# Norm gain multiplied in at the end of each sublayer, weight split of unit 1 and squares re-ordered on the Scalar engine, final norm shared by two engines, TensorE warm-up matmuls

A Trainium2 kernel in raw Bass, reviewed for correctness before it was run.

## The reference

~~~python
import jax, jax.numpy as jnp
from jax import lax
import numpy as np
D_MODEL = 1024
BATCH = 1
SEQ = 256
DEPTH = 2
ATT_HEADS = 8
ATT_HEAD_DIM = 64
ATT_WIDTH = ATT_HEADS * ATT_HEAD_DIM
MLSTM_HEADS = 4
MLSTM_HEAD_DIM = 128
MLSTM_WIDTH = MLSTM_HEADS * MLSTM_HEAD_DIM
CONV_WIDTH = 4
GMLP_GROUPS = 4
GMLP_GROUP_DIM = 128
GMLP_WIDTH = GMLP_GROUPS * GMLP_GROUP_DIM
CHUNK = 128
D_FF = 2816
FFN_RES = 0.5
N_BRANCH = 3
EPS = 1e-6
SPLITS = (3 * ATT_WIDTH, ATT_HEADS,
          2 * MLSTM_WIDTH, MLSTM_WIDTH, MLSTM_HEADS, MLSTM_HEADS, MLSTM_WIDTH,
          2 * GMLP_WIDTH, N_BRANCH * D_MODEL)
D_IN = 3 * ATT_WIDTH + ATT_HEADS + 3 * MLSTM_WIDTH + 2 * MLSTM_HEADS + MLSTM_WIDTH + 2 * GMLP_WIDTH + N_BRANCH * D_MODEL
kernel_name = 'hybrid_fox_mlstm_gmlp_macaron'
def rmsnorm(x, g):
    xf = x.astype(jnp.float32)
    y = xf * lax.rsqrt(jnp.mean(xf * xf, axis=-1, keepdims=True) + EPS)
    return (y * g.astype(jnp.float32)).astype(x.dtype)
def swiglu(h, w_gate, w_up, w_down):
    return (jax.nn.silu(h @ w_gate) * (h @ w_up)) @ w_down
def causal_depthwise_conv(x, w):
    return lax.conv_general_dilated(
        x, w[:, None, :].astype(x.dtype), window_strides=(1,),
        padding=[(CONV_WIDTH - 1, 0)], dimension_numbers=('NWC', 'WIO', 'NWC'),
        feature_group_count=x.shape[-1])
def forgetting_attention(q, k, v, f_pre):
    B, S, H, Dh = q.shape
    nblk = S // CHUNK
    logf = jax.nn.log_sigmoid(f_pre.astype(jnp.float32))
    c = jnp.transpose(jnp.cumsum(logf, axis=1), (0, 2, 1))
    q_blocks = q.reshape(B, nblk, CHUNK, H, Dh).transpose(1, 0, 3, 2, 4)
    c_blocks = c.reshape(B, H, nblk, CHUNK).transpose(2, 0, 1, 3)
    kpos = jnp.arange(S)
    scale = Dh ** -0.5
    def one_block(args):
        blk, qb, cb = args
        s = jnp.einsum('bhqd,bkhd->bhqk', qb, k, preferred_element_type=jnp.float32) * scale
        s = s + cb[..., :, None] - c[..., None, :]
        qpos = blk * CHUNK + jnp.arange(CHUNK)
        s = jnp.where(kpos[None, :] <= qpos[:, None], s, -jnp.inf)
        p = jax.nn.softmax(s, axis=-1)
        return jnp.einsum('bhqk,bkhd->bqhd', p.astype(v.dtype), v)
    out = lax.map(one_block, (jnp.arange(nblk), q_blocks, c_blocks))
    return out.transpose(1, 0, 2, 3, 4).reshape(B, S, H * Dh)
def mlstm_chunkwise(q, k, v, i_pre, f_pre):
    B, S, H, Dh = q.shape
    nc = S // CHUNK
    f32 = jnp.float32
    def to_chunks(a):
        a = a.astype(f32).reshape((B, nc, CHUNK, H) + a.shape[3:])
        return jnp.moveaxis(a, (1, 3), (0, 2))
    qc = to_chunks(q) * (Dh ** -0.5)
    kc = to_chunks(k)
    vc = to_chunks(v)
    lfc = to_chunks(jax.nn.log_sigmoid(f_pre.astype(f32)))
    lic = to_chunks(i_pre)
    causal = jnp.tril(jnp.ones((CHUNK, CHUNK), dtype=bool))
    def step(carry, inp):
        C, n, m = carry
        qb, kb, vb, lf, li = inp
        b = jnp.cumsum(lf, axis=-1)
        a = b + m[..., None]
        dmat = jnp.where(causal, b[..., :, None] - b[..., None, :] + li[..., None, :], -jnp.inf)
        m_t = jnp.maximum(a, jnp.max(dmat, axis=-1))
        w_intra = jnp.exp(dmat - m_t[..., None])
        w_inter = jnp.exp(a - m_t)
        qk = jnp.einsum('bhtd,bhsd->bhts', qb, kb) * w_intra
        num = jnp.einsum('bhts,bhsv->bhtv', qk, vb) + w_inter[..., None] * jnp.einsum('bhvd,bhtd->bhtv', C, qb)
        den = jnp.sum(qk, axis=-1) + w_inter * jnp.einsum('bhd,bhtd->bht', n, qb)
        h = num / jnp.maximum(jnp.abs(den), jnp.exp(-m_t))[..., None]
        bL = b[..., -1]
        g = bL[..., None] - b + li
        m_new = jnp.maximum(bL + m, jnp.max(g, axis=-1))
        w_s = jnp.exp(g - m_new[..., None])
        decay = jnp.exp(bL + m - m_new)
        C_new = decay[..., None, None] * C + jnp.einsum('bhs,bhsv,bhsd->bhvd', w_s, vb, kb)
        n_new = decay[..., None] * n + jnp.einsum('bhs,bhsd->bhd', w_s, kb)
        return (C_new, n_new, m_new), h
    init = (jnp.zeros((B, H, Dh, Dh), f32), jnp.zeros((B, H, Dh), f32), jnp.zeros((B, H), f32))
    _, hs = lax.scan(step, init, (qc, kc, vc, lfc, lic))
    return jnp.moveaxis(hs, (0, 2), (1, 3)).reshape(B, S, H, Dh)
def chunked_spatial_gating(u, v, w_s, b_s):
    B, S, _ = v.shape
    nc = S // CHUNK
    vc = v.reshape(B, nc, CHUNK, GMLP_GROUPS, GMLP_GROUP_DIM)
    w = jnp.where(jnp.tril(jnp.ones((CHUNK, CHUNK), dtype=bool)), w_s, 0.0).astype(v.dtype)
    mixed = jnp.einsum('gts,bcsgd->bctgd', w, vc) + b_s.T.astype(v.dtype)[None, None, :, :, None]
    return u * mixed.reshape(B, S, GMLP_WIDTH)
def token_mixer(h, w_in, b_f_att, b_i_ml, b_f_ml, conv_ml, norm_ml_head, norm_gmlp,
                w_spatial, b_spatial, w_br_att, w_br_ml, w_br_gmlp, w_out):
    B, S, _ = h.shape
    split_points = [int(p) for p in np.cumsum(SPLITS)[:-1]]
    proj = h @ w_in
    att_qkv, att_f, ml_qk, ml_v, ml_i, ml_f, ml_o, gm_uv, gates = jnp.split(proj, split_points, axis=-1)
    q_a, k_a, v_a = [t.reshape(B, S, ATT_HEADS, ATT_HEAD_DIM) for t in jnp.split(att_qkv, 3, axis=-1)]
    y_att = forgetting_attention(q_a, k_a, v_a, att_f + b_f_att)
    qk_m = jax.nn.silu(causal_depthwise_conv(ml_qk, conv_ml))
    q_m, k_m = [t.reshape(B, S, MLSTM_HEADS, MLSTM_HEAD_DIM) for t in jnp.split(qk_m, 2, axis=-1)]
    v_m = ml_v.reshape(B, S, MLSTM_HEADS, MLSTM_HEAD_DIM)
    h_m = mlstm_chunkwise(q_m, k_m, v_m, ml_i + b_i_ml, ml_f + b_f_ml)
    h_m = rmsnorm(h_m, norm_ml_head.reshape(MLSTM_HEADS, MLSTM_HEAD_DIM)).reshape(B, S, MLSTM_WIDTH)
    y_ml = jax.nn.sigmoid(ml_o) * h_m.astype(h.dtype)
    u_c, v_c = jnp.split(jax.nn.gelu(gm_uv), 2, axis=-1)
    y_gm = chunked_spatial_gating(u_c, rmsnorm(v_c, norm_gmlp), w_spatial, b_spatial)
    g = jax.nn.sigmoid(gates).reshape(B, S, N_BRANCH, D_MODEL)
    merged = (g[:, :, 0] * (y_att @ w_br_att)
              + g[:, :, 1] * (y_ml @ w_br_ml)
              + g[:, :, 2] * (y_gm @ w_br_gmlp))
    return merged @ w_out
def setup_inputs(seed: int = 0) -> dict:
    key = jax.random.key(seed)
    ks = jax.random.split(key, 25)
    f32 = jnp.float32
    def nrm(k, shape, scale):
        return jax.random.normal(k, shape, f32) * scale
    def gain(k, shape):
        return 1.0 + 0.02 * jax.random.normal(k, shape, f32)
    out_scale = (2 * DEPTH) ** -0.5
    return {
        'x': nrm(ks[0], (BATCH, SEQ, D_MODEL), 1.0),
        'norm_ffn1': gain(ks[1], (DEPTH, D_MODEL)),
        'ffn1_gate': nrm(ks[2], (DEPTH, D_MODEL, D_FF), D_MODEL ** -0.5),
        'ffn1_up': nrm(ks[3], (DEPTH, D_MODEL, D_FF), D_MODEL ** -0.5),
        'ffn1_down': nrm(ks[4], (DEPTH, D_FF, D_MODEL), D_FF ** -0.5 * out_scale),
        'norm_mix': gain(ks[5], (DEPTH, D_MODEL)),
        'w_in': nrm(ks[6], (DEPTH, D_MODEL, D_IN), D_MODEL ** -0.5),
        'b_f_att': jnp.linspace(1.0, 5.0, ATT_HEADS, dtype=f32)[None, :] + nrm(ks[7], (DEPTH, ATT_HEADS), 0.1),
        'b_i_ml': nrm(ks[8], (DEPTH, MLSTM_HEADS), 0.1),
        'b_f_ml': jnp.linspace(3.0, 6.0, MLSTM_HEADS, dtype=f32)[None, :] + nrm(ks[9], (DEPTH, MLSTM_HEADS), 0.1),
        'conv_ml': nrm(ks[10], (DEPTH, CONV_WIDTH, 2 * MLSTM_WIDTH), CONV_WIDTH ** -0.5),
        'norm_ml_head': gain(ks[11], (DEPTH, MLSTM_WIDTH)),
        'norm_gmlp': gain(ks[12], (DEPTH, GMLP_WIDTH)),
        'w_spatial': nrm(ks[13], (DEPTH, GMLP_GROUPS, CHUNK, CHUNK), CHUNK ** -0.5),
        'b_spatial': 1.0 + nrm(ks[14], (DEPTH, GMLP_GROUPS, CHUNK), 0.1),
        'w_br_att': nrm(ks[15], (DEPTH, ATT_WIDTH, D_MODEL), ATT_WIDTH ** -0.5),
        'w_br_ml': nrm(ks[16], (DEPTH, MLSTM_WIDTH, D_MODEL), MLSTM_WIDTH ** -0.5),
        'w_br_gmlp': nrm(ks[17], (DEPTH, GMLP_WIDTH, D_MODEL), GMLP_WIDTH ** -0.5),
        'w_out': nrm(ks[18], (DEPTH, D_MODEL, D_MODEL), D_MODEL ** -0.5 * out_scale),
        'norm_ffn2': gain(ks[19], (DEPTH, D_MODEL)),
        'ffn2_gate': nrm(ks[20], (DEPTH, D_MODEL, D_FF), D_MODEL ** -0.5),
        'ffn2_up': nrm(ks[21], (DEPTH, D_MODEL, D_FF), D_MODEL ** -0.5),
        'ffn2_down': nrm(ks[22], (DEPTH, D_FF, D_MODEL), D_FF ** -0.5 * out_scale),
        'norm_final': gain(ks[23], (D_MODEL,)),
    }
def reference(x, norm_ffn1, ffn1_gate, ffn1_up, ffn1_down, norm_mix, w_in, b_f_att, b_i_ml, b_f_ml,
              conv_ml, norm_ml_head, norm_gmlp, w_spatial, b_spatial, w_br_att, w_br_ml, w_br_gmlp,
              w_out, norm_ffn2, ffn2_gate, ffn2_up, ffn2_down, norm_final):
    for l in range(DEPTH):
        x = x + FFN_RES * swiglu(rmsnorm(x, norm_ffn1[l]), ffn1_gate[l], ffn1_up[l], ffn1_down[l])
        x = x + token_mixer(rmsnorm(x, norm_mix[l]), w_in[l], b_f_att[l], b_i_ml[l], b_f_ml[l],
                            conv_ml[l], norm_ml_head[l], norm_gmlp[l], w_spatial[l], b_spatial[l],
                            w_br_att[l], w_br_ml[l], w_br_gmlp[l], w_out[l])
        x = x + FFN_RES * swiglu(rmsnorm(x, norm_ffn2[l]), ffn2_gate[l], ffn2_up[l], ffn2_down[l])
    return rmsnorm(x, norm_final)
_drawn_inputs = setup_inputs
def setup_inputs(seed=0):
    import zlib
    import numpy as np
    out = dict(_drawn_inputs(seed))
    spreads = {}
    factors = {'norm_ffn1': 8.0,
     'norm_mix': 4.808,
     'b_i_ml': 64.0,
     'norm_ml_head': 64.0,
     'norm_gmlp': 27.357,
     'norm_ffn2': 8.0,
     'norm_final': 8.4,
     'b_spatial': 3.741}
    for name, (base, spread) in spreads.items():
        noise = np.random.default_rng([zlib.crc32(name.encode()), seed]).standard_normal(out[name].shape)
        drawn = base * np.exp(spread * noise) if base else spread * noise
        out[name] = __import__('jax').numpy.asarray(drawn.astype(out[name].dtype))
    for name, factor in factors.items():
        out[name] = (out[name] * factor).astype(out[name].dtype)
    return out
~~~

## The kernel before

This version passed the check below.

Parts that the change does not touch are left out, as marked.

~~~python
from contextlib import ExitStack
import concourse.bass as bass
from concourse import mybir
F32 = mybir.dt.float32
F32R = mybir.dt.float32r
BF16 = mybir.dt.bfloat16
ALU = mybir.AluOpType
ACT = mybir.ActivationFunctionType
AX = mybir.AxisListType
P = 128
EPS = 1e-6
NEG = -1e30
RING = 3
LOAD_INC = 96
class Chain:
    def __init__(self, engine, sem, layer, per_layer):
        self.engine, self.sem, self.n, self.per_layer = engine, sem, 0, per_layer
        self.base = layer * per_layer
    def __call__(self, instruction):
        instruction.then_inc(self.sem, 1)
        self.n += 1
        self.engine.wait_ge(self.sem, self.base + self.n)
    def end(self):
        assert self.n == self.per_layer, (self.n, self.per_layer)
def trunk(nc, x, norm_ffn1, ffn1_gate, ffn1_up, ffn1_down, norm_mix, w_in, b_f_att, b_i_ml, b_f_ml,
          conv_ml, norm_ml_head, norm_gmlp, w_spatial, b_spatial, w_br_att, w_br_ml, w_br_gmlp,
          w_out, norm_ffn2, ffn2_gate, ffn2_up, ffn2_down, norm_final, out):
    DEPTH, D, DFF = ffn1_gate.shape
    S = x.shape[1]
    NT = S // P
    KD = D // P
    AH = b_f_att.shape[1]
    MH = b_i_ml.shape[1]
    AW, MW = w_br_att.shape[1], w_br_ml.shape[1]
    DH = AW // AH
    NTAP = conv_ml.shape[1]
    CB = 512
    WB = 256
    NB = DFF // WB
    NGATE = 3 * D // CB
    MF, MI, AF = 0, 32, 64
    SMALL = AF + AH
    GROUP = 3 * CB + AH
    assert NT == 2 and KD == 8 and AW == MW == CB and AH == 2 * MH and DH == 64 and GROUP == 3 * CB + 2 * MH
    FFN_UNITS = 3 * NB
    U_SMALL = FFN_UNITS
    U_WI = U_SMALL + 2
    U_GATE = U_WI + 18
    U_BR = U_GATE + 2 * NGATE
    U_OUT = U_BR + 6
    U_FFN2 = U_OUT + 4
    UNITS = U_FFN2 + FFN_UNITS
    assert UNITS % RING == 0 and FFN_UNITS % RING == 0 and U_FFN2 % RING == 0
    ATT_SCALE = DH ** -0.5
    ML_SCALE = float(P) ** -0.5
    TURN_BANKS, MERGED_BANKS = (4, 6), (2, 4)
    PROWS = 2 * MH + NTAP * KD
    with ExitStack() as ctx:
        def sb(name, shape, dt=F32):
            return ctx.enter_context(nc.sbuf_tensor(name, shape, dt))
        def sem(name):
            return ctx.enter_context(nc.semaphore(name))
        ps = ctx.enter_context(nc.psum_tensor("ps", [P, 8, 512], F32))
# ... lines 64 to 121 left out
        squared = gates[:, 3:5].rearrange("p b t n -> p b (t n)")
        ssq, rstd = tiny[:, 0:2], tiny[:, 2:4]
        mhalf, eps_col = tiny[:, 4:5], tiny[:, 5:6]
        inv_width = {D: tiny[:, 6:7], CB: tiny[:, 7:8], P: tiny[:, 8:9]}
# ... lines 126 to 132 left out
        m_prev = tiny[0:MH, 80:81]
        li_row = r_row[:, S:2 * S]
        dtmp, half_rstd = tiny[:, 84:88], tiny[:, 88:90]
        diag = gates[:, 5, 0, 0:S].rearrange("p (t n) -> p t n", t=NT)
        x_loaded, par_loaded, gain_loaded = sem("x_loaded"), sem("par_loaded"), sem("gain_loaded")
        raw_loaded = [sem(f"raw_loaded{i}") for i in range(RING)]
        bias_cleared = sem("bias_cleared")
        const_ready, masks_ready = sem("const_ready"), sem("masks_ready")
        par_turned, wsT_copied, wsT_ready = sem("par_turned"), sem("wsT_copied"), sem("wsT_ready")
        hi_ready = sem("hi_ready")
        lo_ready = sem("lo_ready")
        unit_done = sem("unit_done")
        x_ready, ssq_ready, rstd_ready, xhat_ready = sem("x_ready"), sem("ssq_ready"), sem("rstd_ready"), sem("xhat_ready")
        ones_ready = sem("ones_ready")
        xT_turned, xT_hi_ready, xT_lo_ready = sem("xT_turned"), sem("xT_hi_ready"), sem("xT_lo_ready")
        acc_done = sem("acc_done")
        gu0_done, silu_done, h_ready = sem("gu0_done"), sem("silu_done"), sem("h_ready")
        hT_turned, hT_hi_ready, hT_lo_ready = sem("hT_turned"), sem("hT_hi_ready"), sem("hT_lo_ready")
        feat_evac, tok_evac = sem("feat_evac"), sem("tok_evac")
        diag_ready, rstd_row_done, rstd_row_ready = sem("diag_ready"), sem("rstd_row_done"), sem("rstd_row_ready")
        gate0_done, gate_evac = sem("gate0_done"), sem("gate_evac")
        br_done, br_evac, merged_ready = sem("br_done"), sem("br_evac"), sem("merged_ready")
        dve_chain, act_chain, pool_chain = sem("dve_chain"), sem("act_chain"), sem("pool_chain")
        gelu_v_done, gelu_u_done, gssq_ready, grstd_ready, vhat_ready = (
            sem("gelu_v_done"), sem("gelu_u_done"), sem("gssq_ready"), sem("grstd_ready"), sem("vhat_ready"))
# ... lines 158 to 176 left out
        def _(sp):
            def at(ap, layer):
                return ap[bass.ds(layer, 1)]
            def load(layer, j, slot, parts, turn=0):
                sp.wait_ge(lo_ready, UNITS * layer + j + RING * turn + 1)
                for dst, src in parts:
                    sp.dma_start(dst, src).then_inc(raw_loaded[slot], LOAD_INC // len(parts))
            def gate_up(layer, j, slot, wg, wu, half, t, turn=0):
                dst = w_raw[:, slot, :].rearrange("p (k n) -> p k n", k=4)
# ... lines 186 to 202 left out
            def load_gain(n, row):
                sp.wait_ge(xhat_ready, 4 * n)
                sp.dma_start(gain[:, :], row.partition_broadcast(P)).then_inc(gain_loaded, 16)
            def w_in_block(layer, j, slot, col, half, turn=0):
                dst = w_raw[:, slot, :].rearrange("p (k n) -> p k n", k=4)
# ... lines 208 to 213 left out
            for t in range(NT):
                sp.dma_start(xs[:, t, :], x[0, t * P:(t + 1) * P, :]).then_inc(x_loaded, 16)
            with sp.Fori(0, DEPTH, 1) as l:
                sp.wait_ge(lo_ready, UNITS * l + 1)
                sp.dma_start(gain[:, :], at(norm_ffn1, l).rearrange("o n -> (o n)").partition_broadcast(P)).then_inc(gain_loaded, 16)
                def parameters():
                    small = [(prow[0:MH, :], at(norm_ml_head, l).rearrange("o (c p) -> (o c) p", p=P)),
# ... lines 221 to 225 left out
                    for r, v in ((AF, b_f_att), (MI, b_i_ml), (MF, b_f_ml)):
                        small.append((lb[r:r + v.shape[1], :], at(v, l).rearrange("o h -> h o")))
                    sp.wait_ge(bias_cleared, 1)
                    with nc.allow_non_contiguous_dma(reason="a bias per head"):
                        for dst, src in small:
                            sp.dma_start(dst, src).then_inc(par_loaded, 16)
                ffn_loads(l, 0, ffn1_gate, ffn1_up, ffn1_down, parameters,
                          lambda: load_gain(3 * l + 1, at(norm_mix, l).rearrange("o n -> (o n)")))
                for half in range(2):
                    j = U_SMALL + half
                    dst = w_raw[:, j % RING, 0:4 * SMALL].rearrange("p (k n) -> p k n", k=4)
                    src = at(w_in, l).rearrange("o (k p) n -> p (o k) n", p=P)[:, 4 * half:4 * half + 4, :]
                    ca, cm = 3 * CB, GROUP + 3 * CB
                    with nc.allow_non_contiguous_dma(reason="16 gate columns"):
                        load(l, j, j % RING, [(dst[:, :, AF:AF + AH], src[:, :, ca:ca + AH]),
                                              (dst[:, :, MF:MF + MH], src[:, :, cm + MH:cm + 2 * MH]),
                                              (dst[:, :, MI:MI + MH], src[:, :, cm:cm + MH])])
                with sp.Fori(0, 3, 1) as g:
                    for c in range(6):
                        w_in_block(l, U_WI + c, (U_WI + c) % RING, g * GROUP + (c // 2) * CB, c % 2, 2 * g)
                for b in range(2 * NGATE):
                    w_in_block(l, U_GATE + b, (U_GATE + b) % RING, 2 * GROUP + 3 * CB + (b // 2) * CB, b % 2)
                for r, w in enumerate((w_br_gmlp, w_br_ml, w_br_att)):
                    for a in range(2):
                        rows256(l, U_BR + 2 * r + a, (U_BR + 2 * r + a) % RING, w, a)
                load_gain(3 * l + 2, at(norm_ffn2, l).rearrange("o n -> (o n)"))
                for a in range(4):
                    rows256(l, U_OUT + a, (U_OUT + a) % RING, w_out, a)
                ffn_loads(l, U_FFN2, ffn2_gate, ffn2_up, ffn2_down, lambda: None, lambda: None)
            load_gain(3 * DEPTH, norm_final)
            for j in range(2):
                sp.wait_ge(lo_ready, UNITS * DEPTH + j + 1)
                src = ffn1_gate[0, j * P:(j + 1) * P, 0:2048]
                for k in range(2):
                    sp.dma_start(w_raw[:, j, k * 1024:(k + 1) * 1024], src[:, k * 1024:(k + 1) * 1024]).then_inc(raw_loaded[j], LOAD_INC // 2)
            for j in range(2):
                sp.wait_ge(raw_loaded[j], LOAD_INC * (UNITS * DEPTH // RING + 1))
            for t in range(NT):
                sp.wait_ge(xhat_ready, 4 * 3 * DEPTH + 2 * t + 2)
                sp.dma_start(out[0, t * P:(t + 1) * P, :], xhat[:, t, :]).then_inc(out_stored, 16)
            sp.wait_ge(out_stored, 16 * NT)
        @block.gpsimd
        def _(pool):
            steps = [0]
            def chain(ins):
                ins.then_inc(pool_chain, 1)
                steps[0] += 1
                pool.wait_ge(pool_chain, steps[0])
            nc.gpsimd.memset(lb[:, :], 0.0).then_inc(bias_cleared, 1)
            chain(nc.gpsimd.memset(ident[:, :], 0.0))
            chain(nc.gpsimd.affine_select(out=ident[:, :], in_=ident[:, :], compare_op=ALU.not_equal, fill=1.0,
                                          base=0, pattern=[[-1, P]], channel_multiplier=1))
            nc.gpsimd.memset(zeros16[:, :], 0.0).then_inc(const_ready, 1)
            chain(nc.gpsimd.memset(mhalf, -0.5))
            chain(nc.gpsimd.memset(eps_col, EPS))
            for width, col in inv_width.items():
                chain(nc.gpsimd.memset(col, 1.0 / width))
            def inv_root(order, dst, src, width, ready):
                shape = [P, src.shape[1]]
                order(nc.gpsimd.tensor_tensor(src, src, inv_width[width].to_broadcast(shape), ALU.mult))
                order(nc.gpsimd.tensor_tensor(src, src, eps_col.to_broadcast(shape), ALU.add))
                nc.gpsimd.tensor_tensor(dst, src, mhalf.to_broadcast(shape), ALU.pow).then_inc(ready, 1)
            def norm(order, n):
                for t in range(NT):
# ... lines 290 to 321 left out
        def _(act):
            def split(layer, j, turn=0, width=2048):
                slot = j % RING
                act.wait_ge(raw_loaded[slot], LOAD_INC * (UNITS // RING * layer + j // RING + turn + 1))
                act.wait_ge(unit_done, UNITS * layer + j + RING * turn + 1)
                nc.scalar.copy(w_hi[:, slot, 0:width], w_raw[:, slot, 0:width]).then_inc(hi_ready, 1)
            def pe_has(layer, j, turn=0):
                act.wait_ge(unit_done, UNITS * layer + j + RING * turn + RING + 1)
            def turn_in(group, banks=TURN_BANKS, parts=range(4)):
                for i in parts:
# ... lines 332 to 334 left out
                    nc.scalar.copy(xT_hi[:, 4 * q:4 * q + 4, t * P:(t + 1) * P], src).then_inc(xT_hi_ready, 1)
            def squares(n, tiles=(0, 1)):
                for t in tiles:
                    act.wait_ge(x_ready, 2 * n + t + 1)
                    nc.scalar.activation(squared[:, t, :], xs[:, t, :], ACT.Square,
                                         accum_out=ssq[:, t:t + 1]).then_inc(ssq_ready, 1)
            def silus(layer, call, b, t):
                act.wait_ge(gu0_done, NB * call + t + 1)
                nc.scalar.activation(silu[:, 0, :], ps[:, 4, 0:WB], ACT.Silu, scale=rstd[:, 0:1]).then_inc(silu_done, 1)
            def silu1():
                nc.scalar.activation(silu[:, 1, :], ps[:, 5, 0:WB], ACT.Silu, scale=rstd[:, 1:2]).then_inc(silu_done, 1)
            def hT(call, t, last=0):
                act.wait_ge(hT_turned, NB * call + t + 1)
                nc.scalar.copy(hT_hi[last], ps[:, 6 + last, :].rearrange("p (k n) -> p k n", k=2)).then_inc(hT_hi_ready, 1)
            def ffn(l, call, b, n, next_width=2048):
                split(l, b + RING)
                act.wait_ge(rstd_ready, 2 * n + 2)
                silus(l, call, b, 0)
                pe_has(l, b + 1)
                silu1()
                split(l, b + 1 + RING)
                def block(t):
                    hT(call, t - 1)
                    split(l, b + 2, t)
                    silus(l, call, b, t)
                    pe_has(l, b, t)
                    silu1()
                with act.Fori(1, NB - 1, 1) as t:
                    block(t)
                    split(l, b + 3, t)
                    split(l, b + 4, t)
                block(NB - 1)
                hT(call, NB - 1, 1)
                split(l, b + FFN_UNITS, 0, next_width)
                split(l, b + FFN_UNITS + 1, 0, next_width)
            act.sem_inc(tok_evac, 1)
            for j in range(2):
                split(0, j)
            with act.Fori(0, DEPTH, 1) as l:
                order = Chain(act, act_chain, l, 4)
                squares(3 * l, [0])
                turn_in(4 * l)
                squares(3 * l, [1])
                split(l, 2)
                ffn(l, 2 * l, 0, 3 * l, 4 * SMALL)
                squares(3 * l + 1)
                turn_in(4 * l + 1)
                split(l, FFN_UNITS - 1 + RING)
                act.wait_ge(rstd_ready, 2 * (3 * l + 1) + 2)
                order(nc.scalar.mul(half_rstd, rstd, 0.5))
                def projection(g):
                    pe_has(l, U_WI + 5, 2 * g)
                    for t in range(NT):
                        ins = nc.scalar.activation(tokv[:, g, t, :], ps[:, 4 + t, :], ACT.Copy, scale=rstd[:, t:t + 1])
                    ins.then_inc(tok_evac, 1)
                def gate_tile(b, t):
                    nc.scalar.activation(gates[:, b, t, :], ps[:, 4 + t, :], ACT.Tanh, scale=half_rstd[:, t:t + 1]).then_inc(gate_evac, 1)
                def step(s, work):
                    if U_GATE <= s < U_BR and (s - U_GATE) % 2:
# ... lines 394 to 400 left out
                    if U_WI <= s < U_GATE and (s - U_WI) % 6 == 5:
                        projection((s - U_WI) // 6)
                    split(l, s + RING)
                    work()
                def gm_gelu_u():
# ... lines 406 to 417 left out
                def log1p():
                    act.wait_ge(z_ready, l + 1)
                    rows = ls_rows[0:SMALL, :]
                    order(nc.scalar.activation(rows, z_rows[0:SMALL, :], ACT.Abs))
                    nc.scalar.activation(rows, rows, ACT.Exp, scale=-1.0).then_inc(expz_ready, 1)
                    act.wait_ge(exp1_ready, l + 1)
                    nc.scalar.activation(rows, rows, ACT.Ln).then_inc(lnz_ready, 1)
# ... lines 425 to 430 left out
                def ml_out_gate():
                    act.wait_ge(feat_evac, 6 * l + 7)
                    order(nc.scalar.activation(so, so, ACT.Tanh, scale=0.5))
                    nc.scalar.activation(so, so, ACT.Copy, scale=0.5, bias=0.5).then_inc(so_ready, 1)
                def ml_decay():
                    act.wait_ge(decay_done, l + 1)
# ... lines 437 to 474 left out
                for i in range(U_OUT - U_SMALL - 1):
                    step(U_SMALL + i, lambda i=i: [f() for f in work.get(i, [])])
                turn_in(4 * l + 2, MERGED_BANKS)
                for j in range(U_OUT - 1, U_OUT + 3):
                    split(l, j + RING)
                squares(3 * l + 2, [0])
                turn_in(4 * l + 3)
                squares(3 * l + 2, [1])
                split(l, U_FFN2 - 1 + RING)
                ffn(l, 2 * l + 1, U_FFN2, 3 * l + 2)
                order.end()
            squares(3 * DEPTH)
        @block.vector
        def _(dve):
            dve.sem_inc(lo_ready, RING)
            def split(layer, j, turn=0, width=2048):
                slot = j % RING
                dve.wait_ge(hi_ready, UNITS * layer + j + RING * turn + 1)
                nc.vector.tensor_tensor(w_lo[:, slot, 0:width], w_raw[:, slot, 0:width],
                                        w_hi[:, slot, 0:width].bitcast(F32), ALU.subtract).then_inc(lo_ready, 1)
            def pe_has(layer, j, turn=0):
                dve.wait_ge(unit_done, UNITS * layer + j + RING * turn + RING + 1)
            def residual(l, n, last_unit, t, q):
                if 2 * t + q < 3:
                    dve.wait_ge(acc_done, 3 * (n - 1) + 2 * t + q + 1)
                else:
                    pe_has(l, last_unit)
                sl = slice(512 * q, 512 * q + 512)
                ins = nc.vector.scalar_tensor_tensor(out=xs[:, t, sl], in0=ps[:, 2 * t + q, :], scalar=0.5, in1=xs[:, t, sl],
                                                     op0=ALU.mult, op1=ALU.add)
                if q == 1:
                    ins.then_inc(x_ready, 1)
            def have_x(n, t):
                dve.wait_ge(x_ready, 2 * n + t + 1)
            def gained(t, q):
                sl = slice(512 * q, 512 * q + 512)
                nc.vector.tensor_tensor(xhat[:, t, sl], xs[:, t, sl], gain[:, sl], ALU.mult).then_inc(xhat_ready, 1)
            def normed(n, t, q):
                dve.wait_ge(rstd_ready, 2 * n + t + 1)
                sl = slice(512 * q, 512 * q + 512)
                nc.vector.scalar_tensor_tensor(out=xhat[:, t, sl], in0=xs[:, t, sl], scalar=rstd[:, t:t + 1],
                                               in1=gain[:, sl], op0=ALU.mult, op1=ALU.mult).then_inc(xhat_ready, 1)
            def have_gain(n):
                dve.wait_ge(gain_loaded, 16 * (n + 1))
            def lo_in(group, i, banks=TURN_BANKS):
                t, q = i // 2, i % 2
                dve.wait_ge(xT_hi_ready, 4 * group + i + 1)
                src = ps[:, banks[t] + q, :].rearrange("p (c n) -> p c n", c=4)
                sl = (slice(None), slice(4 * q, 4 * q + 4), slice(t * P, (t + 1) * P))
                nc.vector.tensor_tensor(xT_lo[sl], src, xT_hi[sl].bitcast(F32), ALU.subtract).then_inc(xT_lo_ready, 1)
            def hidden(call, t):
                for i in range(NT):
                    dve.wait_ge(silu_done, 2 * NB * call + 2 * t + i + 1)
                    nc.vector.scalar_tensor_tensor(out=h[:, i, :], in0=ps[:, 4 + i, WB:2 * WB], scalar=rstd[:, i:i + 1],
                                                   in1=silu[:, i, :], op0=ALU.mult, op1=ALU.mult).then_inc(h_ready, 1)
            def hT(call, t, last=0):
                dve.wait_ge(hT_hi_ready, NB * call + t + 1)
                nc.vector.tensor_tensor(hT_lo[last], ps[:, 6 + last, :].rearrange("p (k n) -> p k n", k=2),
                                        hT_hi[last].bitcast(F32), ALU.subtract).then_inc(hT_lo_ready, 1)
            def ffn(l, call, b, next_width=2048):
                split(l, b + RING)
                hidden(call, 0)
                split(l, b + 1 + RING)
                def block(t):
                    hT(call, t - 1)
                    split(l, b + 2, t)
                    hidden(call, t)
                with dve.Fori(1, NB - 1, 1) as t:
                    block(t)
                    split(l, b + 3, t)
                    split(l, b + 4, t)
                block(NB - 1)
                hT(call, NB - 1, 1)
                split(l, b + FFN_UNITS, 0, next_width)
            dve.wait_ge(x_loaded, 32)
            dve.sem_inc(x_ready, NT)
            split(0, 0)
            dve.sem_inc(feat_evac, 2)
            nc.vector.memset(ones[:, :], 1.0).then_inc(ones_ready, 1)
            DVE_PER_LAYER = 41
            with dve.Fori(0, DEPTH, 1) as l:
                order = Chain(dve, dve_chain, l, DVE_PER_LAYER)
                have_gain(3 * l)
                have_x(3 * l, 1)
                for t in range(NT):
                    for q in range(2):
                        gained(t, q)
                for i in range(4):
                    lo_in(4 * l, i)
                for j in (1, 2):
                    split(l, j)
                ffn(l, 2 * l, 0, 4 * SMALL)
                split(l, FFN_UNITS + 1, 0, 4 * SMALL)
                n = 3 * l + 1
                for t in range(NT):
                    for q in range(2):
                        residual(l, n, FFN_UNITS - 1, t, q)
                have_gain(n)
                have_x(n, 1)
                for t in range(NT):
                    for q in range(2):
                        gained(t, q)
                for i in range(4):
                    lo_in(4 * l + 1, i)
                dve.wait_ge(rstd_ready, 2 * n + 2)
                for t in range(NT):
                    ins = nc.vector.tensor_scalar(diag[:, t, :], ident[:, :], rstd[:, t:t + 1], None, ALU.mult)
                ins.then_inc(diag_ready, 1)
                split(l, FFN_UNITS - 1 + RING)
                def projection(c, g):
                    pe_has(l, U_WI + 2 * c + 1, 2 * g)
                    if c == 0 and g == 0:
                        dve.wait_ge(rstd_row_ready, l + 1)
                    nc.vector.scalar_tensor_tensor(
                        out=featT[:, 2 * g + c], in0=ps[:, 2 * c:2 * c + 2, :].rearrange("p b (h t) -> p (b h) t", h=2),
                        scalar=ATT_SCALE if c == 0 and g == 0 else 1.0, in1=rstd_row[:, :].unsqueeze(1).to_broadcast([P, 4, S]),
                        op0=ALU.mult, op1=ALU.mult).then_inc(feat_evac, 1)
                def conv(chunks):
                    dve.wait_ge(feat_evac, 6 * l + 2 + 3 + chunks[0] // MH)
# ... lines 594 to 612 left out
                def log_sigmoid():
# ... lines 614 to 620 left out
                    order(nc.vector.tensor_tensor(z_rows[0:SMALL, :], ps[0:SMALL, 4, 0:S], rstd_row[0:SMALL, :], ALU.mult))
                    nc.vector.tensor_scalar(z_rows[0:SMALL, :], z_rows[0:SMALL, :], lb[0:SMALL, 0:1], None, ALU.add).then_inc(z_ready, 1)
                    dve.wait_ge(expz_ready, l + 1)
                    nc.vector.tensor_scalar(ls_rows[0:SMALL, :], ls_rows[0:SMALL, :], 1.0, None, ALU.add).then_inc(exp1_ready, 1)
                    dve.wait_ge(lnz_ready, l + 1)
                    nc.vector.scalar_tensor_tensor(out=ls_rows[0:SMALL, :], in0=z_rows[0:SMALL, :], scalar=0.0,
                                                   in1=ls_rows[0:SMALL, :], op0=ALU.min, op1=ALU.subtract).then_inc(ls_ready, 1)
                def row_scans():
                    lf, li = ls_rows[MF:MF + MH, :], li_row[0:MH, :]
# ... lines 630 to 640 left out
                    order(nc.vector.tensor_scalar(r_row[0:MH, S + P:2 * S], g_[:, 0:P], m[:, P - 1:P], None, ALU.subtract))
                    nc.vector.tensor_scalar(m, m, -1.0, None, ALU.mult).then_inc(rows_ready, 1)
                    order(nc.vector.tensor_tensor_scan(negc[AF:AF + AH, :], ls_rows[AF:AF + AH, :], ls_rows[AF:AF + AH, :], 0.0, ALU.add, ALU.bypass))
                    nc.vector.tensor_scalar(negc[AF:AF + AH, :], negc[AF:AF + AH, :], -1.0, None, ALU.mult).then_inc(negc_ready, 1)
                def gm_mix():
                    dve.wait_ge(spatial_done, l + 1)
# ... lines 647 to 654 left out
                    dve.wait_ge(gelu_u_done, l + 1)
                    nc.vector.tensor_tensor(gm_y, gm_y, gm_u, ALU.mult).then_inc(gm_y_ready, 1)
                def ml_rows_turned():
                    dve.wait_ge(rT_done, l + 1)
# ... lines 659 to 665 left out
                def ml_weights():
                    vw = v_w.rearrange("p (h n) -> p h n", h=MH)
                    ws = tok16[:, 3, :].unsqueeze(2).to_broadcast([P, MH, P])
                    nc.vector.tensor_tensor(vw, ml_v[:, 0, :].rearrange("p (h n) -> p h n", h=MH), ws, ALU.mult).then_inc(v_w_ready, 1)
                    dve.wait_ge(kq_done, l + 1)
                    dve.wait_ge(w_intra_ready, l + 1)
# ... lines 672 to 678 left out
                def ml_outputs():
# ... lines 680 to 689 left out
                    order.n += 1
                    nc.vector.tensor_tensor(heads(hm[:, 1, :]), heads(ps[:, 1, :]), wide(w_inter), ALU.mult).then_inc(dve_chain, 1)
                    order.n += 1
                    dve.wait_ge(dve_chain, order.base + order.n)
                    order(nc.vector.tensor_tensor(hm[:, 1, :], hm[:, 1, :], ps[:, 6, :], ALU.add))
                    nc.vector.tensor_tensor(heads(hm[:, 0, :]), heads(ps[:, 0, :]), wide(rden[:, 0:MH]), ALU.mult)
                    nc.vector.tensor_tensor(heads(hm[:, 1, :]), heads(hm[:, 1, :]), wide(rden[:, MH:2 * MH]), ALU.mult).then_inc(h_num_ready, 1)
                def ml_head_norm():
                    dve.wait_ge(hsq_ready, l + 1)
                    nc.vector.tensor_reduce(hssq, ml_y.rearrange("p (h n) -> p h n", h=2 * MH), AX.X, ALU.add).then_inc(hssq_ready, 1)
                    dve.wait_ge(hrstd_ready, l + 1)
                    all_h = scr[:, 2560:3584].rearrange("p (h n) -> p h n", h=2 * MH)
                    nc.vector.tensor_tensor(all_h, all_h, hrstd.unsqueeze(2).to_broadcast([P, 2 * MH, P]), ALU.mult).then_inc(hn_ready, 1)
                def ml_gain():
                    dve.wait_ge(ml_turned, l + 1)
# ... lines 705 to 714 left out
                def att_max(p):
                    dve.wait_ge(score_done, 4 * l + p + 1)
                    nm = negmax[:, 4 * (p % 2):4 * (p % 2) + 4].rearrange("p (e t) -> p e t", e=2)
                    nc.vector.tensor_reduce(nm[:, :, 1:2], ps[:, 2:4, 0:256], AX.X, ALU.max, negate=True)
                    nc.vector.tensor_reduce(nm[:, :, 0:1], ps[:, 2:4, 256:384], AX.X, ALU.max, negate=True).then_inc(max_ready, 1)
                def att_y(p):
                    c = 4 * (p % 2)
# ... lines 722 to 734 left out
                def merge(r, o):
# ... lines 736 to 743 left out
                    nc.vector.scalar_tensor_tensor(out=first, in0=g, scalar=1.0, in1=ps[:, 4 + o, :],
                                                   op0=ALU.add, op1=ALU.mult).then_inc(br_evac, 1)
                    if r:
                        dve.wait_ge(br_evac, 12 * l + 4 * r + o + 1)
# ... lines 748 to 761 left out
                for i in range(U_OUT - U_SMALL - 1):
                    if i != 36:
                        split(l, U_SMALL + i + RING)
                    w = U_SMALL + i - U_WI
                    if 0 <= w < 18 and w % 6 in (1, 3):
                        projection(w % 6 // 2, w // 6)
                    for f in work.get(i, []):
                        f()
                for i in range(4):
                    lo_in(4 * l + 2, i, MERGED_BANKS)
                for j in range(U_OUT - 2, U_OUT + 2):
                    split(l, j + RING)
                n = 3 * l + 2
                residual(l, n, U_FFN2 - 1, 0, 0)
                residual(l, n, U_FFN2 - 1, 0, 1)
                have_gain(n)
                have_x(n, 0)
                gained(0, 0)
                gained(0, 1)
                residual(l, n, U_FFN2 - 1, 1, 0)
                residual(l, n, U_FFN2 - 1, 1, 1)
                have_x(n, 1)
                gained(1, 0)
                gained(1, 1)
                for i in range(4):
                    lo_in(4 * l + 3, i)
                for j in range(U_OUT + 2, U_OUT + 4):
                    split(l, j + RING)
                ffn(l, 2 * l + 1, U_FFN2)
                for t in range(NT):
                    for q in range(2):
                        residual(l, 3 * l + 3, UNITS - 1, t, q)
                order.end()
            have_gain(3 * DEPTH)
            have_x(3 * DEPTH, 1)
            for t in range(NT):
                for q in range(2):
                    normed(3 * DEPTH, t, q)
        @block.tensor
        def _(pe):
            pe.sem_inc(unit_done, RING)
            def mm3(dst, x_hi, x_lo, w_h, w_l, first, last, feature_major=False):
                for i, (a, b) in enumerate(((x_hi, w_h), (x_hi, w_l), (x_lo, w_h))):
                    if feature_major:
                        a, b = b, a
                    ins = nc.tensor.matmul(dst, a, b, start=first and i == 0, stop=last and i == 2, skip_group_check=True)
                return ins
            def begin(layer, j, turn=0):
                pe.wait_ge(lo_ready, UNITS * layer + j + RING * turn + RING + 1)
            def tok_block(layer, j, half, bank, wait_tile, tile0_done, turn=0):
                begin(layer, j, turn)
                slot = j % RING
                for t in range(NT):
                    wait_tile(t)
                    for k in range(4):
                        xk = (slice(None), 4 * half + k, slice(t * P, (t + 1) * P))
                        wk = slice(512 * k, 512 * k + 512)
                        ins = mm3(ps[:, bank + t, :], xT_hi[xk], xT_lo[xk], w_hi[:, slot, wk], w_lo[:, slot, wk],
                                  half == 0 and k == 0, half == 1 and k == 3)
# ... lines 821 to 828 left out
            def turn_norm(n, t, q):
                pe.wait_ge(xhat_ready, 4 * n + 2 * t + q + 1)
                turn(xhat, t, q)
            def have_xT(group, i):
                pe.wait_ge(xT_lo_ready, 4 * group + i + 1)
            def ffn(l, call, b, group, n):
# ... lines 835 to 858 left out
                def clear_acc():
                    pe.wait_ge(x_ready, 2 * n + 2)
                    for bank in range(4):
                        nc.tensor.matmul(ps[:, bank, :], zeros16[:, 0:P], zeros16[:, :], start=True, stop=True)
                turn_norm(n, 0, 0)
                turn_norm(n, 0, 1)
# ... lines 865 to 869 left out
                with pe.Fori(1, NB - 1, 1) as i:
                    block(i)
                    down_tile(b + 4, 1, 0).then_inc(unit_done, 1)
                block(NB - 1)
                pe.wait_ge(h_ready, 2 * NB * call + 2 * NB)
                turn_h(1)
                down_tile(b + 4, 1, 0).then_inc(unit_done, 1)
                pe.wait_ge(hT_lo_ready, NB * call + NB)
                begin(l, b + FFN_UNITS - 1)
                down_tile(b + FFN_UNITS - 1, 0, 1)
                down_tile(b + FFN_UNITS - 1, 1, 1).then_inc(unit_done, 1)
            pe.wait_ge(const_ready, 1)
            with pe.Fori(0, DEPTH, 1) as l:
                ffn(l, 2 * l, 0, 4 * l, 3 * l)
                for t in range(NT):
                    for q in range(2):
                        turn_norm(3 * l + 1, t, q)
                def feature_block(j, half, bank, turns):
                    begin(l, j, turns)
                    slot = j % RING
                    for c in range(4):
                        for k in range(4):
                            kk = 4 * half + k
                            wk = slice(512 * k + P * c, 512 * k + P * c + P)
                            ins = mm3(ps[:, bank + c // 2, 256 * (c % 2):256 * (c % 2) + 256], xT_hi[:, kk, :], xT_lo[:, kk, :],
                                      w_hi[:, slot, wk], w_lo[:, slot, wk], half == 0 and k == 0 and c % 2 == 0,
                                      half == 1 and k == 3, feature_major=True)
                    ins.then_inc(unit_done, 1)
                for half in range(2):
# ... lines 899 to 901 left out
                    for k in range(4):
                        wk = slice(SMALL * k, SMALL * k + SMALL)
                        ins = mm3(ps[0:SMALL, 4, 0:S], xT_hi[:, 4 * half + k, :], xT_lo[:, 4 * half + k, :],
                                  w_hi[:, j % RING, wk], w_lo[:, j % RING, wk], half == 0 and k == 0, half == 1 and k == 3,
                                  feature_major=True)
                    ins.then_inc(unit_done, 1)
                pe.wait_ge(par_loaded, 16 * 8 * (l + 1))
                for g in range(4):
                    nc.tensor.transpose(ps[:, 6, P * g:P * g + P], spat_in[:, g, :], ident[:, :])
                nc.tensor.transpose(ps[:, 7, 0:PROWS], prow, ident[0:PROWS, 0:PROWS]).then_inc(par_turned, 1)
                pe.wait_ge(diag_ready, l + 1)
                pe.wait_ge(ones_ready, 1)
                nc.tensor.matmul(ps[:, 5, 0:S], ones[:, :], diag.rearrange("p t n -> p (t n)"), start=True, stop=True).then_inc(rstd_row_done, 1)
                with pe.Fori(0, 3, 1) as g:
                    for c in range(4):
# ... lines 917 to 1058 left out
                for r, ready in enumerate((gm_lo_ready, ml_lo_ready, att_lo_ready)):
                    pe.wait_ge(ready, l + 1)
                    if r == 0:
                        pe.wait_ge(gate_evac, 12 * (l + 1))
# ... lines 1063 to 1099 left out
_INS = ['x', 'norm_ffn1', 'ffn1_gate', 'ffn1_up', 'ffn1_down', 'norm_mix', 'w_in', 'b_f_att', 'b_i_ml', 'b_f_ml',
        'conv_ml', 'norm_ml_head', 'norm_gmlp', 'w_spatial', 'b_spatial', 'w_br_att', 'w_br_ml', 'w_br_gmlp',
        'w_out', 'norm_ffn2', 'ffn2_gate', 'ffn2_up', 'ffn2_down', 'norm_final']
def kernel(**inputs):
# ... lines 1104 to 1109 left out
    for name in _INS:
        a = _np.ascontiguousarray(inputs[name])
        arrays[f"in_{name}_dram"] = a
        args.append(nc.dram_tensor(f"in_{name}_dram", a.shape, _mybir.dt.from_np(a.dtype), kind="ExternalInput").ap())
    shape = inputs["x"].shape
    args.append(nc.dram_tensor("out_0_dram", shape, _mybir.dt.float32, kind="ExternalOutput").ap())
# ... lines 1116 to 1119 left out
~~~

## The change

Each sublayer's residual add now runs straight into the next norm's gain multiply, tile by tile, through one helper `next_x`, so transposes for the next norm can begin while the second tile is still being evacuated. The first norm's gain multiply moves ahead of the layer loop. The Scalar engine takes the transposed tiles before it computes squares and splits unit 1 at the top of each layer, which removes one dummy load at the end. The final output is `xhat * rstd`, one tile on ScalarE and the other on VectorE, and 14 zero matmuls keep TensorE busy while the first data arrives.

~~~diff
--- before.py
+++ after.py
@@ -141,8 +141,9 @@
         par_turned, wsT_copied, wsT_ready = sem("par_turned"), sem("wsT_copied"), sem("wsT_ready")
         hi_ready = sem("hi_ready")
         lo_ready = sem("lo_ready")
         unit_done = sem("unit_done")
+        y0_ready, y1_ready = sem("y0_ready"), sem("y1_ready")
         x_ready, ssq_ready, rstd_ready, xhat_ready = sem("x_ready"), sem("ssq_ready"), sem("rstd_ready"), sem("xhat_ready")
         ones_ready = sem("ones_ready")
         xT_turned, xT_hi_ready, xT_lo_ready = sem("xT_turned"), sem("xT_hi_ready"), sem("xT_lo_ready")
         acc_done = sem("acc_done")
@@ -252,17 +253,17 @@
                 for a in range(4):
                     rows256(l, U_OUT + a, (U_OUT + a) % RING, w_out, a)
                 ffn_loads(l, U_FFN2, ffn2_gate, ffn2_up, ffn2_down, lambda: None, lambda: None)
             load_gain(3 * DEPTH, norm_final)
-            for j in range(2):
+            for j in range(1):
                 sp.wait_ge(lo_ready, UNITS * DEPTH + j + 1)
                 src = ffn1_gate[0, j * P:(j + 1) * P, 0:2048]
                 for k in range(2):
                     sp.dma_start(w_raw[:, j, k * 1024:(k + 1) * 1024], src[:, k * 1024:(k + 1) * 1024]).then_inc(raw_loaded[j], LOAD_INC // 2)
-            for j in range(2):
+            for j in range(1):
                 sp.wait_ge(raw_loaded[j], LOAD_INC * (UNITS * DEPTH // RING + 1))
-            for t in range(NT):
-                sp.wait_ge(xhat_ready, 4 * 3 * DEPTH + 2 * t + 2)
+            for t, ready in enumerate((y0_ready, y1_ready)):
+                sp.wait_ge(ready, 1)
                 sp.dma_start(out[0, t * P:(t + 1) * P, :], xhat[:, t, :]).then_inc(out_stored, 16)
             sp.wait_ge(out_stored, 16 * NT)
         @block.gpsimd
         def _(pool):
@@ -365,19 +366,18 @@
                     split(l, b + 4, t)
                 block(NB - 1)
                 hT(call, NB - 1, 1)
                 split(l, b + FFN_UNITS, 0, next_width)
-                split(l, b + FFN_UNITS + 1, 0, next_width)
             act.sem_inc(tok_evac, 1)
-            for j in range(2):
-                split(0, j)
+            split(0, 0)
             with act.Fori(0, DEPTH, 1) as l:
                 order = Chain(act, act_chain, l, 4)
-                squares(3 * l, [0])
                 turn_in(4 * l)
-                squares(3 * l, [1])
+                split(l, 1)
+                squares(3 * l)
                 split(l, 2)
                 ffn(l, 2 * l, 0, 3 * l, 4 * SMALL)
+                split(l, FFN_UNITS + 1, 0, 4 * SMALL)
                 squares(3 * l + 1)
                 turn_in(4 * l + 1)
                 split(l, FFN_UNITS - 1 + RING)
                 act.wait_ge(rstd_ready, 2 * (3 * l + 1) + 2)
@@ -483,8 +483,11 @@
                 split(l, U_FFN2 - 1 + RING)
                 ffn(l, 2 * l + 1, U_FFN2, 3 * l + 2)
                 order.end()
             squares(3 * DEPTH)
+            act.wait_ge(xhat_ready, 4 * 3 * DEPTH + 2)
+            act.wait_ge(rstd_ready, 2 * 3 * DEPTH + 1)
+            nc.scalar.activation(xhat[:, 0, :], xhat[:, 0, :], ACT.Copy, scale=rstd[:, 0:1]).then_inc(y0_ready, 1)
         @block.vector
         def _(dve):
             dve.sem_inc(lo_ready, RING)
             def split(layer, j, turn=0, width=2048):
@@ -508,15 +511,19 @@
                 dve.wait_ge(x_ready, 2 * n + t + 1)
             def gained(t, q):
                 sl = slice(512 * q, 512 * q + 512)
                 nc.vector.tensor_tensor(xhat[:, t, sl], xs[:, t, sl], gain[:, sl], ALU.mult).then_inc(xhat_ready, 1)
-            def normed(n, t, q):
-                dve.wait_ge(rstd_ready, 2 * n + t + 1)
-                sl = slice(512 * q, 512 * q + 512)
-                nc.vector.scalar_tensor_tensor(out=xhat[:, t, sl], in0=xs[:, t, sl], scalar=rstd[:, t:t + 1],
-                                               in1=gain[:, sl], op0=ALU.mult, op1=ALU.mult).then_inc(xhat_ready, 1)
             def have_gain(n):
                 dve.wait_ge(gain_loaded, 16 * (n + 1))
+            def next_x(l, n, last_unit):
+                for t in range(NT):
+                    for q in range(2):
+                        residual(l, n, last_unit, t, q)
+                    if t == 0:
+                        have_gain(n)
+                    have_x(n, t)
+                    for q in range(2):
+                        gained(t, q)
             def lo_in(group, i, banks=TURN_BANKS):
                 t, q = i // 2, i % 2
                 dve.wait_ge(xT_hi_ready, 4 * group + i + 1)
                 src = ps[:, banks[t] + q, :].rearrange("p (c n) -> p c n", c=4)
@@ -547,34 +554,26 @@
                 hT(call, NB - 1, 1)
                 split(l, b + FFN_UNITS, 0, next_width)
             dve.wait_ge(x_loaded, 32)
             dve.sem_inc(x_ready, NT)
-            split(0, 0)
             dve.sem_inc(feat_evac, 2)
             nc.vector.memset(ones[:, :], 1.0).then_inc(ones_ready, 1)
+            have_gain(0)
+            for t in range(NT):
+                for q in range(2):
+                    gained(t, q)
+            split(0, 0)
             DVE_PER_LAYER = 41
             with dve.Fori(0, DEPTH, 1) as l:
                 order = Chain(dve, dve_chain, l, DVE_PER_LAYER)
-                have_gain(3 * l)
-                have_x(3 * l, 1)
-                for t in range(NT):
-                    for q in range(2):
-                        gained(t, q)
                 for i in range(4):
                     lo_in(4 * l, i)
                 for j in (1, 2):
                     split(l, j)
                 ffn(l, 2 * l, 0, 4 * SMALL)
                 split(l, FFN_UNITS + 1, 0, 4 * SMALL)
                 n = 3 * l + 1
-                for t in range(NT):
-                    for q in range(2):
-                        residual(l, n, FFN_UNITS - 1, t, q)
-                have_gain(n)
-                have_x(n, 1)
-                for t in range(NT):
-                    for q in range(2):
-                        gained(t, q)
+                next_x(l, n, FFN_UNITS - 1)
                 for i in range(4):
                     lo_in(4 * l + 1, i)
                 dve.wait_ge(rstd_ready, 2 * n + 2)
                 for t in range(NT):
@@ -770,34 +769,19 @@
                 for i in range(4):
                     lo_in(4 * l + 2, i, MERGED_BANKS)
                 for j in range(U_OUT - 2, U_OUT + 2):
                     split(l, j + RING)
-                n = 3 * l + 2
-                residual(l, n, U_FFN2 - 1, 0, 0)
-                residual(l, n, U_FFN2 - 1, 0, 1)
-                have_gain(n)
-                have_x(n, 0)
-                gained(0, 0)
-                gained(0, 1)
-                residual(l, n, U_FFN2 - 1, 1, 0)
-                residual(l, n, U_FFN2 - 1, 1, 1)
-                have_x(n, 1)
-                gained(1, 0)
-                gained(1, 1)
+                next_x(l, 3 * l + 2, U_FFN2 - 1)
                 for i in range(4):
                     lo_in(4 * l + 3, i)
                 for j in range(U_OUT + 2, U_OUT + 4):
                     split(l, j + RING)
                 ffn(l, 2 * l + 1, U_FFN2)
-                for t in range(NT):
-                    for q in range(2):
-                        residual(l, 3 * l + 3, UNITS - 1, t, q)
+                next_x(l, 3 * l + 3, UNITS - 1)
                 order.end()
-            have_gain(3 * DEPTH)
-            have_x(3 * DEPTH, 1)
-            for t in range(NT):
-                for q in range(2):
-                    normed(3 * DEPTH, t, q)
+            dve.wait_ge(xhat_ready, 4 * 3 * DEPTH + 4)
+            dve.wait_ge(rstd_ready, 2 * 3 * DEPTH + 2)
+            nc.vector.tensor_scalar(xhat[:, 1, :], xhat[:, 1, :], rstd[:, 1:2], None, ALU.mult).then_inc(y1_ready, 1)
         @block.tensor
         def _(pe):
             pe.sem_inc(unit_done, RING)
             def mm3(dst, x_hi, x_lo, w_h, w_l, first, last, feature_major=False):
@@ -878,8 +862,10 @@
                 begin(l, b + FFN_UNITS - 1)
                 down_tile(b + FFN_UNITS - 1, 0, 1)
                 down_tile(b + FFN_UNITS - 1, 1, 1).then_inc(unit_done, 1)
             pe.wait_ge(const_ready, 1)
+            for _ in range(14):
+                nc.tensor.matmul(ps[:, 0, :], zeros16[:, 0:P], zeros16[:, :], start=True, stop=True)
             with pe.Fori(0, DEPTH, 1) as l:
                 ffn(l, 2 * l, 0, 4 * l, 3 * l)
                 for t in range(NT):
                     for q in range(2):
~~~

## The check

The check is the build for the chip, then a run in the instruction-level simulator with its race detector on. The run must end, and the outputs must be finite and agree with the reference within bounds. The ways it can end:

A. it passes
B. a data race: two accesses to the same memory (SBUF, PSUM or DRAM) that nothing orders, a PSUM bank conflict among them
C. a semaphore race: a wait that different increments can meet, or an increment or clear that is not ordered with a wait and can change what the wait sees
D. deadlock or hang: instructions wait on each other for ever, whether the build finds the cycle, the simulator stops, or the run times out
E. NaN or inf turns up in an output or on the way
F. wrong values: finite, but they differ from the reference by more than the check allows
G. a read of memory that was never written or still holds another tile's data, or an access out of bounds
H. the build refuses the kernel: no space, an operand or instruction that the hardware rules do not allow, or a check of the builder such as low-precision accumulation
I. the chip stops the program with an error

## The review, before the run

**Weight ring.** The riskiest part is the move of unit 1's high split.
- ACT now splits unit 0 before the loop and units 1 and 2 in `split(l, 1)` and `split(l, 2)`. `ffn` then takes 3 up to `FFN_UNITS`, `split(l, FFN_UNITS + 1, 0, 4 * SMALL)` follows, then `FFN_UNITS + 2`. The second `ffn` ends at `UNITS`, which is unit 0 of the next layer. No index is skipped or repeated.
- DVE's sequence is unchanged, so `hi_ready` still matches unit for unit.
- After the last layer both engines need only unit `UNITS * DEPTH`. `for j in range(1)` loads it into slot 0 with 2 × 48 = 96 increments, which is what ACT and SP wait for. All 2048 columns are written.

**Deadlock at the top of a layer.** ACT's `split(l, 1)` now sits behind `turn_in(4 * l)`.
- `turn_in` needs PE transposes, which need `xhat_ready` and, for tile 1 behind `clear_acc`, `x_ready`, both raised by DVE.
- DVE already ran all four `lo_in` before `split(l, 1)`, so PE could never need unit 1 before all four turns.
- `squares` feeds only the Pool norm and `rstd_ready`, which is first needed in `silus`. There is no cycle.

**Gain buffer.**
- Loads in order are n = 0 to 6, and `have_gain(6)` wants 112 = 7 × 16.
- `load_gain(n)` waits `xhat_ready >= 4n`, so all four `gained` of norm n−1 are over. This holds with the first four moved before the loop.
- The load for norm 3(l+1) waits `lo_ready >= UNITS * (l + 1) + 1`, which means the split of unit UNITS−3. DVE passes that before `next_x(l, 3 * l + 3, UNITS - 1)`, and after `gained` of norm 3l+2. No overwrite and no hang.
- The final load's wait of 24 is met before the last FFN.

**xs and xhat.**
- In `next_x`, `have_x(n, t)` follows the residual that increments `x_ready`, so DVE's read after its own write is ordered.
- The pre-loop `gained` follows `dve.wait_ge(x_loaded, 32)` and `have_gain(0)`.
- An xhat overwrite follows PE's earlier transposes through `xT_turned`, ACT's copies and DVE's four `lo_in`.

**PSUM.** Tile 0 can now be turned into banks 4 and 5 while DVE still reads banks 2 and 3 for `residual(1, *)`; these are different banks.
- Banks 4 to 7 had their last FFN readers (`hidden`, `hT`) earlier in DVE's program.
- `clear_acc` on banks 0 to 3 waits `x_ready >= 2n + 2`, hence both tiles' residuals.
- In the mixer, the small-gate matmuls span all 256 tokens and need tile 1's xT, which lies behind `residual(1, 1)`.
- The warm-up writes bank 0 from `zeros16` after `const_ready`. Nothing else touches bank 0 then, and PE re-clears it.

**Final norm.**
- ACT waits `xhat_ready >= 26` and `rstd_ready >= 13`; DVE waits 28 and 14. These are the totals after seven norms.
- The two engines own different halves of xhat.
- The stores wait on `y0_ready` and `y1_ready`, each incremented once by the instruction that produces the data.
- The in-place forms overlap exactly, and the operand shapes match existing uses (`ACT.Copy` with `scale=rstd[:, t:t + 1]`, `tensor_scalar` for `diag`).

**rstd and ssq reuse.** Pool overwrites rstd only after squares, which wait for `x_ready`. That is after the last `hidden`, which is itself after the silus.

**Numerics.** `(x * gain) * rstd` differs from the old order only in fp32 rounding. `DVE_PER_LAYER` is untouched because `next_x` uses no chain.

**Least trust.** `gained(0, q)` after an FFN now runs while PE may still be in the last `down_tile(..., 1, 1)`, which reads `hT_hi[1]`, `hT_lo[1]` and the weights. This is safe unless those buffers share bytes with xhat, whose allocation is in the omitted lines. Nothing shown suggests sharing: hT is written as a rounded high part and viewed through `bitcast(F32)`, whereas xhat is used directly, without a bitcast. The mixer's norm already ran interleaved, but beside a different PE phase, so it does not settle this point.

Chances: A 89%, B 4%, C 1%, D 2%, E 0.5%, F 1.5%, G 0.5%, H 1%, I 0.5%.

Forecast: A.

## The result

The version passed the check.

## Why

The version built, ran to the end and matched the reference with the race detector on. No run with a part left out is shown, so the slips below are not run.

**Unit 1's high split.** The Scalar engine now splits unit 0 before the loop and unit 1 in `split(l, 1)`, after `turn_in(4 * l)`. The call removed from `ffn` returns after the first feed-forward block as `split(l, FFN_UNITS + 1, 0, 4 * SMALL)`. Every unit is therefore still split once and in order, and `hi_ready` stays unit for unit with the Vector engine's wait.

Had that last line been forgotten, `hi_ready` would stop at `FFN_UNITS + 1` in layer 0. The Vector engine's `split(l, FFN_UNITS + 1, 0, 4 * SMALL)` wants `FFN_UNITS + 2` and stands before `next_x`. The Scalar engine would then wait in `squares(3 * l + 1)` for `x_ready`, which only that `next_x` raises. The two would wait for ever.

**One dummy load fewer.** After the last layer only unit `UNITS * DEPTH` is still split on the Scalar engine. The single load brings 2 × 48 = 96 into `raw_loaded[0]`. Had the last call of `ffn` still made its second split, the Scalar engine would wait on `raw_loaded[1]` for a load nobody issues, and `y0_ready` would never come.

**Gain.** `load_gain` waits for `xhat_ready` at `4 * n`, so norm n−1 has finished with the buffer. The load at the top of a later layer waits for `UNITS * l + 1` on `lo_ready`. Since `lo_ready` starts at `RING` = 3, this means the third-last unit of the layer before has been split. On the Vector engine that split follows the gain multiplies of the second feed-forward norm and precedes the closing `next_x`. The overwrite is ordered, and `have_gain(n)` does not wait for its own later work.

**Residual into gain.** `x_ready` starts at 2 and gains 2 per norm, so `have_x(n, t)` asks for exactly the residual of tile t. The increment sits on the q = 1 half, which follows the q = 0 half on the same queue. Without `have_x`, `gained` would read `xs` with no semaphore wait after the write.

**Early transposes.** `TURN_BANKS` sends tile 0 to banks 4 and 5, while tile 1's residual reads banks 2 and 3. `clear_acc` waits for `2 * n + 2`, so both tiles' residuals are done before banks 0 to 3 are cleared.

**Final norm.** `xhat_ready` ends at 4 + 2 × 3 × 4 = 28 and `rstd_ready` at 14. The scaling instructions wait for 26 and 13, and for 28 and 14. The stores wait for `y0_ready` and `y1_ready`. Had they kept the old wait on `xhat_ready`, that count would now be met by the gain multiply alone, and a store could race the scaling or send unscaled data.

**Numerics and warm-up.** `(xs * gain) * rstd` changes only fp32 rounding from the old order. The 14 warm-up matmuls follow `const_ready` and write bank 0, which `clear_acc` later overwrites with `start=True`.

The evidence does not settle where `xhat` and `hT_hi` lie in memory, since the allocations are omitted. The clean race check says that no conflicting accesses were reported. The pass also says nothing on whether the change is faster.

## On a chip

The run shown is a simulator run, so a chip run is still open, including whether the 14 zero matmuls help. The Trainium skill's page "TensorE: Matmul & The Clock Gate" says the array drops back to half clock after an idle window of about 3.4 µs, so a long wait between the warm-up and the first real work could undo it. Whether such a wait occurs is not shown.

## The review in hindsight

The forecast was right. The deciding step was following unit 1 through both calls of `ffn`: the review matched the removed call against the restored `split(l, FFN_UNITS + 1, 0, 4 * SMALL)`, `split(l, 1)` at the next layer's top and the single dummy load of 96. It then counted the final thresholds, 26 and 13, 28 and 14, against seven norms.

The check for a cycle at the layer top was also sound. The Vector engine already ran its four `lo_in` before `split(l, 1)` in the version that passed, so the TensorE could not have needed unit 1 earlier than all four transposes.

The place named as least trusted, `gained(0, q)` running beside the last `down_tile`, was an overlap that the old order ruled out after a feed-forward block and the new order allows. It could not be closed from the printed lines because the allocations are omitted. The review weighed it as a small chance and did not turn it into a forecast, which was the right use of it.

## What to carry to other kernels

When a step moves across a loop boundary, list the unit or norm numbers each engine handles before, inside and after the loop, and match them to the dummy loads and final waits. When a semaphore's increment now marks an earlier stage of the same buffer, as `xhat_ready` does here at the end, check that each consumer of the finished value waits on a later event. When work starts earlier, check which banks and buffers the neighbouring engine may still be using at that moment.
